# A change to a kernel

A Trainium2 kernel in raw Bass. Each change is traced through the code before it is run; then its result is given, and at the end why.

## The inputs

From the reference program:

~~~python
D_MODEL = 1024
BATCH = 1
SEQ = 256
DEPTH = 2
N_MIXERS = 2
SSM_EXPAND = 2
SSM_D_INNER = SSM_EXPAND * D_MODEL
SSM_HEADDIM = 64
SSM_N_HEADS = SSM_D_INNER // SSM_HEADDIM
SSM_N_GROUPS = 8
SSM_HEADS_PER_GROUP = SSM_N_HEADS // SSM_N_GROUPS
SSM_D_STATE = 128
SSM_CONV_K = 4
SSM_CHUNK = 128
SSM_CONV_DIM = SSM_D_INNER + 2 * SSM_N_GROUPS * SSM_D_STATE
SSM_IN_DIM = SSM_D_INNER + SSM_CONV_DIM + SSM_N_HEADS
ATTN_HEAD_DIM = 64
ATTN_N_HEADS = D_MODEL // (2 * ATTN_HEAD_DIM)
ATTN_V_DIM = 2 * ATTN_HEAD_DIM
ATTN_QKV_DIM = 3 * D_MODEL
ROT_DIM = ATTN_HEAD_DIM // 4
ROPE_THETA = 500000.0
Q_BLOCK = 128
MOE_GROUPS = 4
MOE_EXPERTS_PER_GROUP = 8
MOE_N_EXPERTS = MOE_GROUPS * MOE_EXPERTS_PER_GROUP
MOE_TOP_K = 2
MOE_D_FF = 512
MOE_BLOCK = 128
DEEPNORM_ALPHA = (2 * DEPTH) ** 0.25
DEEPNORM_BETA = (8 * DEPTH) ** -0.25
NORM_EPS = 1e-5
N_SSM_LAYERS = (DEPTH + N_MIXERS - 1) // N_MIXERS
N_ATTN_LAYERS = DEPTH // N_MIXERS
N_META = 16
EXPAND = 2
BLOCK = 128
def setup_inputs(seed=0):
    out = dict(first_inputs(seed))
    for name, value in second_inputs(seed + 1).items():
        if name != "x":
            out[name + "_2"] = value
    return out
def setup_inputs(seed=0):
    import zlib
    import numpy as np
    out = dict(_drawn_inputs(seed))
    spreads = {}
    factors = {'ssm_d': 5.437,
     'ssm_norm_w': 3.256,
     'attn_lam_k2': 3.53,
     'attn_subln_w': 5.825,
     'norm_g_2': 6.636,
     'mla_g_q_lat_2': 8.0,
     'mla_g_kv_lat_2': 8.0,
     'mla_g_qn_2': 8.0,
     'mla_g_kn_2': 8.0,
     'swa_g_qn_2': 8.0,
     'swa_g_kn_2': 8.0,
     'swa_sink_2': 8.0,
     'lru_b_a_2': 64.0,
     'lru_b_x_2': 63.924,
     'lru_conv_b_2': 8.0}
    for name, (base, spread) in spreads.items():
        noise = np.random.default_rng([zlib.crc32(name.encode()), seed]).standard_normal(out[name].shape)
        drawn = base * np.exp(spread * noise) if base else spread * noise
        out[name] = jnp.asarray(drawn.astype(out[name].dtype))
    for name, factor in factors.items():
        out[name] = (out[name] * factor).astype(out[name].dtype)
    return out
~~~

## The kernel

This version passes the check below. Parts that the changes do not touch are left out, as marked.

~~~python
import itertools
import math
from contextlib import ExitStack
import numpy as np
import concourse.bass as bass
from concourse import mybir
ALU = mybir.AluOpType
ACT = mybir.ActivationFunctionType
AXX = mybir.AxisListType.X
F32 = mybir.dt.float32
BF16 = mybir.dt.bfloat16
I32 = mybir.dt.int32
U32 = mybir.dt.uint32
U16 = mybir.dt.uint16
NSLOT = 8
# ... lines 16 to 41 left out
class Sig:
    def __init__(self, sem, keys, after=None):
        self.sem, self.keys, self.raised, self.after = sem, list(keys), 0, after
        at = after.end if after else 0
        self.value = {k: at + i + 1 for i, k in enumerate(self.keys)}
        self.end = at + len(self.keys)
    def __call__(self, *key):
        return self.sem, self.value[key]
    def up(self, *key):
        assert self.keys[self.raised] == key, (self.keys[self.raised], key)
        assert not self.after or self.after.raised == len(self.after.keys)
        self.raised += 1
        return self.sem, 1
class Steps:
    def __init__(self, sem):
        self.sem, self.n = sem, 0
    def __call__(self):
        return self.sem, self.n
    def up(self):
        self.n += 1
        return self.sem, 1
class Banks:
    def __init__(self, banks):
        self.banks, self.i, self.gone, self.at = list(banks), 0, {}, {}
    def take(self, key, gone):
        b = self.banks[self.i % len(self.banks)]
        self.i += 1
        before, self.gone[id(b)], self.at[key] = self.gone.get(id(b)), gone, b
        return b, before
    def skip(self, n):
        self.i += n
    def hold(self, key):
        b = self.banks.pop(self.i % len(self.banks))
        self.at[key] = b
        return b, self.gone.get(id(b))
# ... lines 77 to 79 left out
    def give(self, b, gone):
        self.banks.append(b)
        self.gone[id(b)] = gone
# ... lines 83 to 91 left out
def area(t, at, shape):
    n = int(np.prod(shape))
    ap = t[:, at:at + n]
    if len(shape) == 2:
        ap = ap.rearrange("p (a b) -> p a b", a=shape[0])
    elif len(shape) == 3:
        ap = ap.rearrange("p (a b c) -> p a b c", a=shape[0], b=shape[1])
    elif len(shape) == 4:
        ap = ap.rearrange("p (a b c d) -> p a b c d", a=shape[0], b=shape[1], c=shape[2])
    return ap
# ... lines 102 to 110 left out
def build(nc, A, out):
    ctx = ExitStack()
    with ctx:
        def sb(name, shape, dt=F32):
            return ctx.enter_context(nc.sbuf_tensor(name, shape, dt))
        def sem(name):
            return ctx.enter_context(nc.semaphore(name))
        def sig(name, *ranges):
            return Sig(sem(name), each(*ranges))
        def then(before, *ranges):
            return Sig(before.sem, each(*ranges), before)
        ps = [ctx.enter_context(nc.psum_tensor(f"ps{i}", [128, 512], F32)) for i in range(8)]
        ring_t = sb("ring", [128, NSLOT, 4096])
# ... lines 124 to 138 left out
        xT, hm = xl[:, 0:3072].rearrange("p (k t) -> p k t", k=8), xl[:, 3072:4096]
# ... lines 140 to 152 left out
        def kview(k, n, n0=0, w=None):
            return lambda v: v[:, 0:k * n].rearrange("p (k n) -> p k n", k=k)[:, :, n0:n0 + (w or n)]
        def src(w, r0, r1, c0, c1):
            return w[r0:r1, c0:c1].rearrange("(k p) n -> p k n", p=128)
        def project(e, bout, lhs, rhs, ks, start=True, stop=True):
# ... lines 158 to 161 left out
        G8, U8, H8 = range(8), range(8), range(8)
# ... lines 163 to 168 left out
        turned = Sig(sem("turned"), [(s, t, n) for s in ("m0", "f0", "m1") for t in range(2) for n in range(2)])
        xT_in = Sig(sem("xT_in"), turned.keys)
        ln_var, ln_rs = Sig(sem("ln_var"), NORMS), Sig(sem("ln_rs"), NORMS)
        ln_out = Sig(sem("ln_out"), [k + (i,) for k in NORMS for i in range(2)])
# ... lines 173 to 179 left out
        mm_z, zs_in, cs_in = sig("mm_z", G8), sig("zs_in", G8), sig("cs_in", G8)
        tr_x, mm_cb, xd_in, Bl_in = sig("tr_x", G8), sig("mm_cb", G8), sig("xd_in", G8), sig("Bl_in", G8)
        mm_seg, acT_in, dec_d = sig("mm_seg", range(2)), sig("acT_in", range(1)), sig("dec_d", G8, range(2))
        rows_out, rows_in = sem("rows_out"), [sem("rows_in0"), sem("rows_in1")]
        x_in, first_in = [sem("x_in"), rows_out], [sem("first_in"), small_in]
        dec_e, dec_in = sig("dec_e", G8, range(2)), sig("dec_in", G8)
# ... lines 186 to 188 left out
        y_norm, tr_y, ygT_in = sig("y_norm", G8), sig("tr_y", G8), sig("ygT_in", G8)
# ... lines 190 to 193 left out
        listed, tabled = sig("listed", L2, (-1, 0, 1) + tuple(range(2, NE // 2, 2))), then(acum_mm, L2)
        hb1_in, rest_in, hb2_in, hb3_in = (sig(n, L2) for n in ("hb1_in", "rest_in", "hb2_in", "hb3_in"))
        slot_mm, swt_in = sig("slot_mm", L2, P16), sig("swt_in", L2, P16)
        yh = Sig(sem("yh"), [(l, p, n) for l, p, n in each(L2, P16, range(2)) if n or p < NE // 2 - 1])
        gat_mm, xg0, xg1 = sig("gat_mm", L2, P16, range(2)), sig("xg0", L2, P16), sig("xg1", L2, P16)
        silu_in, hs_in = sig("silu_in", L2, P16), sig("hs_in", L2, P16)
        gate_mm = Sig(sem("gate_mm"), [(l, p, a) for l, p in each(L2, P16) for a in ((-1, 0, 1) if p == 1 else (0, 1))])
# ... lines 201 to 203 left out
        last_mm = Sig(sem("last_mm"), [(l, n, t) for l, t, n in each(L2, range(2), range(2))])
        gained = then(conv, L2, ("w", 0, 1))
        tail_in, aside_in = first_in[0], sem("aside_in")
        x_pe, x_dve, x_act, x_dma = sem("x_pe"), sem("x_dve"), sem("x_act"), sem("x_dma")
# ... lines 208 to 219 stand in the diff
        p_in, pT_mm, pT_in, av_mm, av_in = (sig(n, H8) for n in ("p_in", "pT_mm", "pT_in", "av_mm", "av_in"))
        sl_var, sl_rs, sl_in = (sig(n, range(2), range(2)) for n in ("sl_var", "sl_rs", "sl_in"))
        oT_mm, oT_in = sig("oT_mm", range(2), range(2)), sig("oT_in", range(2), range(2))
        ao_mm = sig("ao_mm", range(2), range(2), range(2))
        spl_abs, spl_ln = then(dt_abs, range(1)), then(dt_ln, range(1))
        ZR = [(0, 2), (0, 0), (0, 1), (1, 2), (1, 0), (1, 1)]
        z_sq, z_var, z_rs = Sig(y_sq.sem, ZR, y_sq), Sig(y_var.sem, ZR, y_var), Sig(sem("z_rs"), ZR)
        mz_in, mzT_in = then(ygT_in, range(1)), then(cs_in, range(1))
        mx_in = then(mzT_in, range(1))
        z_in = Sig(y_norm.sem, ZR[1:], y_norm)
        z_mm = Sig(tr_y.sem, [k + (n,) for k in ZR for n in range(2 if k[0] or k[1] < 2 else 1)], tr_y)
        zT_in = Sig(gated.sem, [k + (n,) for k in ZR[1:] for n in range(2)], gated)
        lat_mm = Sig(out_mm.sem, each((2, 0, 1), range(2)), out_mm)
        lat_in, lat_m = then(mz_in, range(2), range(2)), then(off_in, (0, 1))
        kp_in, hm_zero = then(dtA_in, range(1)), then(sl_rs, range(1))
        cleared = then(hm_zero, range(1))
        padded = then(cleared, range(1))
        l_sq, l_var, l_rs, l_in = (sig(n, (2, 0, 1)) for n in ("l_sq", "l_var", "l_rs", "l_in"))
        LT = [(0, 0), (0, 1), (0, 2), (1, 0), (1, 1)]
        lT_mm, lT_in = Sig(sem("lT_mm"), LT), Sig(sem("lT_in"), LT)
        rz_mm, rz_in = then(mm_S, range(2)), then(sc_max, range(2))
        eg_mm, eg_in = then(rz_mm, range(16)), then(expa_e, range(16))
        PQ = [(u, t) for u in U8 for t in range(2 if 0 < u < 4 else 3)]
        pq_mm, pk_mm = Sig(mm_y.sem, PQ, mm_y), Sig(mm_off.sem, [k for k in PQ if k[0] < 5], mm_off)
        pq_in = Sig(sem("pq_in"), [(u, t) for u in U8 for t in range(2 if u else 3)])
        pk_in = Sig(sem("pk_in"), [k for k in pq_in.keys if k[0] < 5])
        pq_m, pk_m, kp_u = then(dte_d, range(4, 8)), then(e_sub, (4,)), sig("kp_u", range(4))
        NR = [(0, 0), (1, 0)] + [x for u in range(1, 8) for x in ([(0, u), (1, u)] if u <= 4 else [(0, u)])]
        nr_sq, nr_var, nr_rs, nr_in = (Sig(sem(n), NR) for n in ("nr_sq", "nr_var", "nr_rs", "nr_in"))
        TU = [(i, u, j) for i, u in NR for j in range(3 if u < 4 else 2)]
# ... lines 250 to 256 stand in the diff
        tp_a = sig("tp_a", U8, range(2), range(3))
        ev_mm, ev_in, mv_in = sig("ev_mm", U8, range(2)), sig("ev_in", U8, range(2)), then(acT_in, range(4))
        EO = [(0, 8, 0, 0), (0, 8, 1, 0), (0, 0, 2, 0)] + [
            (0, 8, 0, 1), (0, 8, 1, 1), (0, 8, 2, 0)] + [
            (1, k, t, 0) for k in (0, 8) for t in ((2, 0, 1) if k else (1, 2))]
        eo_mm = Sig(sem("eo_mm"), EO)
        eo_in = Sig(sem("eo_in"), [(0, 0), (0, 1), (0, 2), (1, 2), (1, 0), (1, 1)])
# ... lines 264 to 272 stand in the diff
                self.sems = [sem(f"slot{i}") for i in range(NSLOT)] + [rows_in[0]]
                self.arrived, self.gone, self.chunks = [0] * NSLOT + [16 * 3], [None] * (NSLOT + 1), {}
                self.order = list(range(NSLOT + 1))
            def add(self, key, pieces, gone, slots=NSLOT):
                s = next(x for x in self.order if x < slots)
                self.last(s)
                self.arrived[s] += 16 * pieces
                self.chunks[key] = (s, self.arrived[s], self.gone[s])
                self.gone[s] = gone
# ... lines 282 to 284 left out
            def view(self, *key):
                s = self.chunks[key][0]
                return xl[:, :] if s == NSLOT else ring_t[:, s, :]
# ... lines 288 to 290 left out
            def before(self, *key):
                return self.chunks[key][2]
        ring = Ring()
        AHEAD = [[("qkv", 0, 0), ("qkv", 0, 1), ("qkv", 0, 2), ("qkv", 1, 2), ("qkv", 1, 0)],
# ... lines 295 to 302 left out
        def ring_moe(l):
            ring.last(NSLOT)
            ring.order.insert(6, ring.order.pop())
            ring.gone[NSLOT] = qkv_mm(1, 2, 1) if l else mm_z(7)
            for p in P16:
                for name, done in (("mg", gate_mm), ("mu", up_mm), ("md", dn_mm)):
                    for a in range(2):
                        if (name, p, a) not in ASIDE:
                            ring.add((name, l, p, a), 2 if (name, p, a) == PARTED or (name, l, p, a) == EARLY else 1,
                                     done(l, p, a), NSLOT + 1)
# ... lines 313 to 319 stand in the diff
        for x in (NSLOT - 1, ring.chunks["ao", 0][0], ring.chunks["ao", 1][0]):
            ring.last(x)
        ring_moe(1)
        E = NSLOT - 2
# ... lines 324 to 351 left out
        t1, t2 = m(2, 32), m(2, 32)
# ... lines 353 to 366 left out
        mx, mi, s4, mxg, shift = m(2, 8), m(2, 8), m(2, 8), m(2, 8), m(40)
# ... lines 368 to 371 left out
        S = m(2, 2, 128)
# ... lines 373 to 382 left out
        ys, hb = area(big, 0, (1024,)), big[:, 1024:4096].bitcast(BF16).rearrange("p (i t n) -> p i t n", i=3, t=2)
# ... lines 384 to 391 left out
        gx, hx, hTx = area(big, 2048, (512,)), area(big, 2560, (512,)), area(big, 3072, (4, 128))
# ... lines 393 to 397 left out
        m = Arena(work, 7680)
        qs, ks_, vs_ = m(2, 512), m(2, 512), [m(2, 512), m(2, 512)]
        ae = [m(2, 384), m(2, 384)]
        aT, osb = [m(3, 128), m(3, 128)], m(4, 2, 128)
# ... lines 402 to 407 stand in the diff
        s2 = [m(3, 2), m(3, 2)]
        mxn, sm, esk = [m(3), m(3)], [m(3), m(3)], m(3)
        spl, sp2, sp3 = m(32), m(32), m(32)
        zt = [area(work, 4608 + t * 1024, (1024,)) for t in range(3)]
        xTu = [area(work, 4608 + t * 1024, (8, 128)) for t in range(2)]
        zdiag = [area(work, 6656 + t * 128, (128,)) for t in range(2)]
        zjunk = [area(big, 1024 + i * 512, (512,)) for i in range(4)]
# ... lines 415 to 417 left out
        lat, junk = area(work, m.at, (3, 704)), area(work, m.at + 2112, (384,))
# ... lines 419 to 421 left out
        tail = ring_t[:, NSLOT - 2:NSLOT, :].rearrange("p s n -> p (s n)")
# ... lines 423 to 435 left out
        rr, tu, hf = [m(2, 2, 272), m(2, 2, 272)], m(2, 2, 272), m(2, 2, 272)
# ... lines 437 to 446 left out
        ab, eb, ob = Banks(ps), Banks(ps), Banks(ps)
# ... lines 448 to 455 left out
        def tensor_in(e, g, part):
# ... lines 457 to 480 left out
            else:
                if j == 0:
                    e.wait_ge(*zs_in(g - 1))
# ... lines 484 to 501 left out
        def tensor_scan(e, g, part):
            i = g % 2
            BT, CT = cs[:, i, 2, :], cs[:, i, 3, :]
            if part == 0:
                e.wait_ge(*cs_in(g))
                if g:
                    e.wait_ge(*yv_in(g - 1))
                    e.wait_ge(*dec_in(g - 1))
# ... lines 510 to 519 left out
            elif part == 1:
                if g == 0:
                    e.wait_ge(consts, 48)
                    e.wait_ge(*dte_d(0))
                    e.wait_ge(*zs_in(0))
                    for t in range(2):
# ... lines 526 to 531 left out
                        last.then_inc(*mm_seg.up(t))
                e.wait_ge(*xd_in(g))
                e.wait_ge(*Bl_in(g))
# ... lines 535 to 537 left out
            elif part == 2:
                e.wait_ge(*dec_in(g))
# ... lines 540 to 555 left out
        def tensor_out(e, k0, t, n):
# ... lines 557 to 560 left out
            if k0 == 0 and t == 1:
                e.wait_ge(*(zs_in(7) if n == 0 else dec_d(7, 1)))
# ... lines 563 to 567 left out
        def tensor_router(e, l, bank, turn, idle):
# ... lines 569 to 571 left out
            for t in range(2):
                for n in range(2):
                    e.wait_ge(*(gained(l, n) if t else ln_out(s, t, n)))
                    tensor_turn(e, s, t, n, turn[n])
                if t == 0:
                    e.wait_ge(*gained(l, "w"))
                    e.matmul(bank[0][:, 128:168], ones[:, :], wsum, start=True, stop=True)
                for n in range(2):
                    e.wait_ge(*xT_in(s, t, n))
# ... lines 581 to 589 left out
        def tensor_ranks(e, l, bank, counts, idle, spent=None):
# ... lines 591 to 598 left out
            e.matmul(bank[:, 32:64], triS, mk[:, 1, :], start=False, stop=True).then_inc(*rank_mm.up(l, 1))
# ... lines 600 to 656 left out
        def tensor_hidden(e, l, p):
# ... lines 658 to 668 left out
            for name, b, done in (("mg", gate_b, gate_mm), ("mu", up_b, up_mm)):
# ... lines 670 to 677 left out
                for a in range(2):
# ... lines 679 to 692 left out
                    for k in range(4):
                        if (name, p, k) == ("mg", 2, 2):
                            e.wait_ge(*xg1(l, 2 + a))
                        if (name, p, a, k) == ("mg", 1, 0, 2):
                            last.then_inc(*done.up(l, 1, -1))
# ... lines 698 to 700 left out
                    last.then_inc(*done.up(l, p, a))
# ... lines 702 to 788 left out
        X_PE = [(t, what) for t in range(2) for what in ("u", "T", "d0", "d1")]
        X_DVE = [(t, what) for t in range(2) for what in ("x", "h", "hT")] + [(2, "shift"), (2, "back")]
        X_ACT = [(t,) for t in range(2)]
# ... lines 792 to 848 left out
        def scalar_crowded(e, l, i, x):
            xp, xd, xa = Sig(x_pe, X_PE), Sig(x_dve, X_DVE), Sig(x_act, X_ACT)
            for t in range(2):
# ... lines 852 to 854 left out
                e.activation(gx, ps[0][:, :], ACT.Silu).then_inc(*xa.up(t))
        def vector_crowded(e, l, i, x):
            xp, xd, xa = Sig(x_pe, X_PE), Sig(x_dve, X_DVE), Sig(x_act, X_ACT)
            for t in range(2):
                e.wait_ge(*xa(t))
# ... lines 860 to 875 left out
        def tensor_qkv(e, hg, w, t, ks=range(8)):
            if t == 0 and ks[0] == 0:
                e.wait_ge(*ring("qkv", hg, w))
            if ks[0] == 0:
                b, gone = ab.take(("qkv", hg, w, t), qkv_in(hg, w, t))
                if gone:
                    e.wait_ge(*gone)
            wv = kview(8, 512)(ring.view("qkv", hg, w))
            last = project(e, ab["qkv", hg, w, t][:, :], lambda k: xT[:, k, t * 128:(t + 1) * 128],
# ... lines 885 to 890 stand in the diff
            for hp in range(2):
                b, gone = ab.take(("qkT", hg, w, hp), qkT_in(hg, w, hp))
                if gone:
                    e.wait_ge(*gone)
                for j in range(2):
                    for t in range(2):
                        last = e.transpose(b[:, j * 256 + t * 128:j * 256 + t * 128 + 128],
                                           s[:, t, (2 * hp + j) * 128:(2 * hp + j + 1) * 128], ident)
                last.then_inc(*qkT_mm.up(hg, w, hp))
        def tensor_scores(e, hd):
            hg, hh = hd // 4, hd % 4
            bb = []
            for c in range(2):
                b, gone = ab.take(("sc", hd, c), sc_exp(hd, c))
                if gone:
                    e.wait_ge(*gone)
                if hd == 0 and c == 0:
                    tensor_warm(e, b, 4)
                e.matmul(b[:, 0:384], identb, cB[:, 5:8, :].rearrange("p a b -> p (a b)"), start=True, stop=True)
                bb.append(b)
            e.wait_ge(*qkT_in(hg, 0, 1))
            e.wait_ge(*qkT_in(hg, 1, 1))
            for q0, k1 in ((0, 128), (128, 256)):
                for c, b in enumerate(bb):
                    pr = slice(64 * c, 64 * c + 64)
                    last = e.matmul(b[:, q0:q0 + k1], qT[hg][pr, hh, q0:q0 + 128], kT[hg][pr, hh, 0:k1], start=False,
                                    stop=True, skip_group_check=True)
                    if q0:
                        last.then_inc(*sc_mm.up(hd, c))
        def tensor_turn_p(e, hd):
            e.wait_ge(*p_in(hd))
            b, gone = ab.take(("pT", hd), pT_in(hd))
            if gone:
                e.wait_ge(*gone)
            for kt in range(3):
                last = e.transpose(b[:, kt * 128:(kt + 1) * 128], ae[hd % 2][:, 0, kt * 128:(kt + 1) * 128], ident)
            last.then_inc(*pT_mm.up(hd))
        def tensor_values(e, hd):
            hg, hh = hd // 4, hd % 4
            b, gone = ab.take(("av", hd), av_in(hd))
            if gone:
                e.wait_ge(*gone)
            e.wait_ge(*pT_in(hd))
            e.wait_ge(*qkv_in(hg, 2, 1))
            v = vs_[hg][:, :, hh * 128:(hh + 1) * 128]
            e.matmul(b[:, 0:128], aT[hd % 2][:, 0, :], v[:, 0, :], start=True, stop=True)
            e.matmul(b[:, 128:256], aT[hd % 2][:, 1, :], v[:, 0, :], start=True, stop=False)
            e.matmul(b[:, 128:256], aT[hd % 2][:, 2, :], v[:, 1, :], start=False, stop=True).then_inc(*av_mm.up(hd))
# ... lines 939 to 963 left out
        def tensor_attention(e):
            for t in range(2):
                if t == 0:
                    tensor_warm(e, row_b[0], 12)
                for n in range(2):
                    e.wait_ge(*ln_out("f0", t, n))
                    tensor_turn(e, "f0", t, n, ps[4 * t + n])
                if t == 0:
                    for n in range(2):
                        e.wait_ge(*xT_in("f0", 0, n))
# ... lines 974 to 976 left out
            e.wait_ge(*lp_in(0))
            e.matmul(ps[7][:, 0:2], ones[:, :], lp, start=True, stop=True).then_inc(*lam_mm.up(0))
            ab.gone[id(ps[7])] = lam_e(0)
            e.wait_ge(*xT_in("f0", 1, 1))
# ... lines 981 to 1006 stand in the diff
            for hd in (4, 5, 6):
                tensor_scores(e, hd + 1)
                tensor_turn_p(e, hd)
                tensor_attn_out(e, 0, (hd - 4) // 2, (hd - 4) % 2)
# ... lines 1011 to 1024 left out
        def meta_proj(e, b, lhs, rhs, ks, cols, start=True, stop=True):
# ... lines 1026 to 1079 left out
        def tensor_rows(e, name, u, wv, cols, evict, evict_m, done):
            for t in range(3):
# ... lines 1082 to 1088 left out
                last.then_inc(*done.up(u, t))
# ... lines 1090 to 1189 left out
        def tensor_even_scores(e, u, j):
# ... lines 1191 to 1195 left out
            for t in range(2):
# ... lines 1197 to 1201 left out
                e.matmul(b[:, far], identb, swm[:, t, far], start=False, stop=True,
                         skip_group_check=True).then_inc(*es_mm.up(u, j, t))
# ... lines 1204 to 1261 left out
        def tensor_even_out(e, n, k0, t, part=None, between=0):
# ... lines 1263 to 1275 left out
            first, final = k0 == 0 and ks[0] == 0, k0 == 8 and ks[-1] == 7
# ... lines 1277 to 1395 left out
        def tensor_odd_first(e, name, c0, c1):
            e.wait_ge(*ring("ow", 0))
            wv = kview(8, 512)(ring.view("ow", 0))
            done, gone_in, skip = (oc_mm, oc_in, 0) if name == "oc" else (og_mm, og_in, 16)
# ... lines 1400 to 1419 left out
        def tensor_odd_gate(e, cb):
            wv = kview(8, 512)(ring.view("ow", cb))
            for j in range(2):
# ... lines 1423 to 1425 left out
                project(e, b[:, 0:256], lambda k: wv[:, k, 256 + j * 128:256 + (j + 1) * 128],
                        lambda k: xT[:, k, 16:272], range(8)).then_inc(*og_mm.up(cb, j))
        def tensor_odd_gates(e, cb):
# ... lines 1429 to 1431 left out
            e.wait_ge(*oc_in(cb, 1))
# ... lines 1433 to 1439 left out
        def tensor_odd_out(e, k0, k1, n):
            c0 = k0 // 8 * 8
            e.wait_ge(*ring("oo", c0, n))
            if n == 0:
                e.wait_ge(*y_in(k1 // 2 - 1))
# ... lines 1445 to 1515 left out
        def scalar_turned(e, s, t, n, bank):
            e.wait_ge(*turned(s, t, n))
            e.copy((xR if s[0] == "m" else xT)[:, 4 * n:4 * n + 4, t * 128:(t + 1) * 128],
                   bank[:, :].rearrange("p (k t) -> p k t", k=4)).then_inc(*xT_in.up(s, t, n))
# ... lines 1520 to 1526 left out
        def scalar_z(e, g):
# ... lines 1528 to 1530 left out
            e.activation(zs[:, g % 2].rearrange("p t n -> p (t n)"), ps[7][:, :], ACT.Silu).then_inc(*zs_in.up(g))
# ... lines 1532 to 1534 left out
        def scalar_mamba(e):
# ... lines 1536 to 1539 left out
            e.activation(t1, t1, ACT.Exp, scale=-1.0).then_inc(*as_.up())
            e.wait_ge(*as_())
            e.activation(t2, t1, ACT.Ln, bias=1.0).then_inc(*dt_ln.up(0))
            e.wait_ge(*mm_z(0))
            e.activation(zs[:, 0, 0], ps[7][:, 0:256], ACT.Silu).then_inc(*as_.up())
            e.activation(zs[:, 0, 1], ps[5][:, 0:256], ACT.Silu).then_inc(*zs_in.up(0))
# ... lines 1546 to 1550 left out
            for g in range(8):
# ... lines 1552 to 1554 left out
                e.copy(Bl, ps[1][:, 0:128]).then_inc(*Bl_in.up(g))
                for t in range(2):
                    e.wait_ge(*dec_d(g, t))
# ... lines 1558 to 1567 left out
                e.copy(S0, ps[6][:, 0:256]).then_inc(*S0_in.up(g))
# ... lines 1569 to 1584 left out
        def scalar_mixed(e, l, turn):
# ... lines 1586 to 1596 left out
            e.activation(s4[:, :, 4], s4[:, :, 3], ACT.Exp).then_inc(*e_exp.up(l))
# ... lines 1598 to 1608 left out
        def scalar_moe(e, l):
            e.wait_ge(*ln_out(f"m{l}", 1, 1))
            e.copy(hb[:, 0], h[:, 0:2, :]).then_inc(*hb1_in.up(l))
            scalar_gathered(e, l, 0)
            for p in P16:
# ... lines 1614 to 1620 left out
                e.copy(hT, th_b[:, :].rearrange("p (f s) -> p f s", f=4)).then_inc(*hT_in.up(l, p))
# ... lines 1622 to 1637 left out
                if p == 0:
                    e.wait_ge(*rest_in(l))
                    e.copy(hb[:, 1], rest).then_inc(*hb2_in.up(l))
                if p == 1:
                    scalar_gathered(e, l, 2)
                    scalar_gathered(e, l, 3)
                if p == 2:
                    scalar_gathered(e, l, 4)
            crowded(e, l, scalar_crowded, x_act, X_ACT, x_go_act, v)
# ... lines 1647 to 1652 stand in the diff
                e.copy((qT, kT)[w][hg][:, 2 * hp:2 * hp + 2, :],
                       ab["qkT", hg, w, hp][:, :].rearrange("p (j t) -> p j t", j=2)).then_inc(*qkT_in.up(hg, w, hp))
        HALF = (slice(0, 128), slice(128, 384))
        def scalar_scores(e, hd):
            i = hd % 2
            e.wait_ge(*sc_max(hd))
            for c in range(2):
                b = ab["sc", hd, c]
                e.activation(ae[i][:, c, 0:128], b[:, 0:128], ACT.Exp, bias=mxs[i][:, c, 0:1], scale=64 ** -0.5,
                             accum_out=sums[i][:, c, 0:1]).then_inc(*as_.up())
                e.activation(ae[i][:, c, 128:384], b[:, 128:384], ACT.Exp, bias=mxs[i][:, c, 1:2], scale=64 ** -0.5,
                             accum_out=sums[i][:, c, 1:2]).then_inc(*sc_exp.up(hd, c))
        def scalar_turned_p(e, hd):
            e.wait_ge(*pT_mm(hd))
            e.copy(aT[hd % 2], ab["pT", hd][:, 0:384].rearrange("p (a b) -> p a b", a=3)).then_inc(*pT_in.up(hd))
        def scalar_values(e, hd):
            b = ab["av", hd]
            e.wait_ge(*av_mm(hd))
            e.copy(osb[:, hd % 4], b[:, 0:256].rearrange("p (t e) -> p t e", t=2)).then_inc(*as_.up())
            e.wait_ge(*as_())
            e.activation(b[:, 0:128], b[:, 0:128], ACT.Square, accum_out=ss[:, hd % 4, 0:1]).then_inc(*as_.up())
            e.activation(b[:, 128:256], b[:, 128:256], ACT.Square, accum_out=ss[:, hd % 4, 1:2]).then_inc(*av_in.up(hd))
# ... lines 1675 to 1679 left out
        def scalar_attention(e):
            for n in range(2):
                scalar_turned(e, "f0", 0, n, ps[n])
            scalar_qkv(e, 0, 0, 0)
            for n in range(2):
                scalar_turned(e, "f0", 1, n, ps[4 + n])
            e.wait_ge(*ln_out("f0", 1, 1))
# ... lines 1687 to 1692 left out
            scalar_qkv(e, 0, 2, 0)
            e.wait_ge(*lam_mm(0))
            e.activation(lam[:, 0:2], ps[7][:, 0:2], ACT.Exp).then_inc(*lam_e.up(0))
            for w in range(3):
                scalar_qkv(e, 0, w, 1)
# ... lines 1698 to 1720 stand in the diff
                scalar_turned_p(e, hd)
                scalar_scores(e, hd + 1)
                scalar_values(e, hd)
            scalar_turned_p(e, 7)
# ... lines 1725 to 1736 left out
        def scalar_proj_q(e, u, rows=(0, 1, 2)):
            for t in rows[0:3 if u == 0 else 2]:
                e.wait_ge(*pq_mm(u, t))
                b = eb["pq", u, t]
                if u < 4:
                    e.copy(UQ[:, t, :, :], b[:, 0:384].rearrange("p (j d) -> p j d", j=2)).then_inc(*pq_in.up(u, t))
                else:
                    e.copy(UQ[:, t, :, 0:128], two(b, 0)).then_inc(*pq_in.up(u, t))
        def scalar_proj_kv(e, u):
            for t in range(2 if u else 3):
# ... lines 1747 to 1749 left out
                e.copy(UK[:, t, :, 0:128], kv4[:, :, 0:128] if u < 4 else two(b, 0)).then_inc(*as_.up())
                e.copy(VM if t == 2 else vb[u % 2][:, t, :, :], kv4[:, :, 128:256] if u < 4 else two(b, 256)).then_inc(*pk_in.up(u, t))
# ... lines 1752 to 1764 left out
        def scalar_turned_unit(e, i, u):
            N, RR, M = ((QN, QR, QM), (KN, KR, KM))[i]
            n = 256 if 0 < u < 4 else 272
            for j in range(3 if u < 4 else 2):
                e.wait_ge(*tu_mm(i, u, j))
                b, to = eb["tu", i, u, j], N[u % 2][:, j, :] if j < 2 else RR[u % 2]
                if u == 0:
                    e.copy(M[:, j, :, :], b[:, 256:384].rearrange("p (u t) -> p u t", u=4)[:, :, 0:16]).then_inc(*as_.up())
                if i and j == 1 and 0 < u < 4:
                    e.wait_ge(*tu_in(1, 0, 2))
                    e.copy(N[u % 2][:, :, 256:272], M[:, 0:2, u, :]).then_inc(*as_.up())
                if i and j == 2 and 0 < u:
                    e.copy(RR[u % 2][:, 256:272], M[:, 2, u, :]).then_inc(*as_.up())
                e.copy(to[:, 0:n], b[:, 0:n]).then_inc(*tu_in.up(i, u, j))
# ... lines 1779 to 1787 left out
        def scalar_even_turned_p(e, u, j):
            for kt in range(3):
                r, nk = (mrows(j), 16) if kt == 2 else (slice(0, 128), 128)
                e.wait_ge(*tp_mm(u, j, kt))
                e.copy(pt[j][r, kt, :], eb["tp", u, j, kt][0:nk, 0:272]).then_inc(*tp_a.up(u, j, kt))
# ... lines 1793 to 1803 left out
        def scalar_even(e):
            e.copy(xT[:, :, 256:272], mzT[:, :, :]).then_inc(*mx_in.up(0))
# ... lines 1806 to 1888 left out
        def scalar_odd_gate(e, cb):
            if cb > 1:
                e.wait_ge(*y_in(cb - 2))
            for j in range(2):
                e.wait_ge(*og_mm(cb, j))
                e.activation(sgt[cb % 2][:, j, 16:272], eb["og", cb, j][:, 0:256], ACT.Silu).then_inc(*og_in.up(cb, j))
        def scalar_root(e, cb):
            e.wait_ge(*sq_in(cb))
            e.activation(tt[cb % 2], tt[cb % 2], ACT.Sqrt).then_inc(*rt_in.up(cb))
        def scalar_odd(e):
            scalar_odd_gate(e, 0)
            for cb in range(8):
                i = cb % 2
                if cb > 1:
                    e.wait_ge(*b_in(cb - 2))
                for x, (ki, j, r) in enumerate(each(range(2), range(2), range(2))):
                    e.wait_ge(*lr_mm(cb, x))
                    e.activation((rr, ii)[ki][i][:, j, r, 16 * r:272], eb["lr", cb, x][:, 16 * r:272], ACT.Sigmoid,
                                 bias=C(("ba", "bx")[ki], 16 * r + 2 * cb + j)).then_inc(*lr_in.up(cb, x))
                e.wait_ge(*lr_in(cb, 3))
                if cb > 1:
                    e.wait_ge(*y_in(cb - 2))
                for dst, scale, done in ((tt[i], spl, lt_in), (aa[i], sp3, la_in)):
                    for j, r in each(range(2), range(2)):
# ... lines 1913 to 1915 left out
                        a.then_inc(*(done.up(cb) if j and r else as_.up()))
# ... lines 1917 to 2057 left out
        def vector_ln_gain(e, s, t):
            e.wait_ge(ln_in, 16 * {"m0": 1, "f0": 3, "m1": 4, "f1": 6}[s])
            for n, c_ in enumerate((slice(0, 512), slice(512, 1024))):
                e.scalar_tensor_tensor(out=h[:, t, c_], in0=macc[t][n][:, :] if s[0] == "f" else h[:, t, c_],
                                       scalar=mv[:, t, 0:1], in1=lnb[:, 0, c_],
                                       op0=ALU.subtract, op1=ALU.mult).then_inc(*vs.up())
# ... lines 2064 to 2073 left out
        def vector_ln_mixed(e, l, acc, done):
# ... lines 2075 to 2078 left out
            e.tensor_reduce(wsum, w8.rearrange("p k n -> p n k"), AXX, ALU.add).then_inc(*gained.up(l, "w"))
# ... lines 2080 to 2085 left out
            for n in range(2):
                c_ = slice(512 * n, 512 * n + 512)
                e.scalar_tensor_tensor(out=h[:, 1, c_], in0=h[:, 1, c_], scalar=mv[:, 1, 0:1], in1=lnb[:, 0, c_],
                                       op0=ALU.subtract, op1=ALU.mult).then_inc(*gained.up(l, n))
# ... lines 2090 to 2094 left out
        def vector_route(e, l, bank):
            iota, ingroup = R("iota")[:, 0:32], R("ingroup")
            for t in range(2):
# ... lines 2098 to 2100 left out
                if t == 0:
                    e.tensor_copy(shift, bank[0][:, 128:168]).then_inc(*vs.up())
# ... lines 2103 to 2125 left out
                if t == 0:
                    e.tensor_scalar(gl[:, 0, 0:4], lg[:, 0:4], mxg[:, 0, 0:1], None, ALU.subtract).then_inc(*vs.up())
        def vector_subs(e, l):
            e.tensor_scalar(gl[:, 1, 0:4], gl[:, 1, 0:4], mxg[:, 1, 0:1], None, ALU.subtract).then_inc(*g_sub.up(l))
            e.tensor_tensor(s4[:, :, 3], mx[:, :, 1], mx[:, :, 0], ALU.subtract).then_inc(*e_sub.up(l))
        def vector_gates(e, l):
            e.wait_ge(*g_exp(l))
            e.tensor_reduce(s4[:, :, 1], gl[:, :, 0:4], AXX, ALU.add).then_inc(*vs.up())
# ... lines 2134 to 2138 left out
            e.reciprocal(s4[:, :, 6], s4[:, :, 5]).then_inc(*vs.up())
            e.wait_ge(*vs())
            e.tensor_tensor(s4[:, :, 7], s4[:, :, 6], s4[:, :, 4], ALU.mult).then_inc(*vs.up())
            e.tensor_tensor(wg, wg, bc(s4[:, :, 6], 2, 32), ALU.mult).then_inc(*vs.up())
            e.wait_ge(*vs())
            e.tensor_tensor(oh, oh, bc(s4[:, :, 7], 2, 32), ALU.mult).then_inc(*vs.up())
# ... lines 2145 to 2147 left out
        def vector_rank(e, l, t):
# ... lines 2149 to 2151 left out
            e.tensor_scalar(rk[:, t, :], rk[:, t, :], 1.0, None, ALU.subtract).then_inc(*ranked.up(l, t))
# ... lines 2153 to 2162 left out
        def vector_table(e, l):
# ... lines 2164 to 2172 left out
            e.tensor_tensor(tmp, wg, tab[:, :, :, 1], ALU.subtract).then_inc(*vs.up())
# ... lines 2174 to 2176 left out
            e.tensor_tensor(tab[:, :, :, 3], tmp, tab[:, :, :, 2], ALU.subtract).then_inc(*tabled.up(l))
# ... lines 2178 to 2185 left out
        def vector_rows(e, l, p, n):
# ... lines 2187 to 2195 left out
            e.scalar_tensor_tensor(out=hs, in0=row_b[n][:, :], scalar=wsl[:, p % 2:p % 2 + 1], in1=ypart(0, n),
                                   op0=ALU.mult, op1=ALU.subtract).then_inc(*vs.up())
# ... lines 2198 to 2200 left out
            e.tensor_tensor(ypart(2, n), hs, ypart(1, n), ALU.subtract).then_inc(*(ys1 if n else ys0).up(l, p))
# ... lines 2202 to 2205 left out
        def vector_moe(e, l):
# ... lines 2207 to 2226 left out
            for p in P16:
# ... lines 2228 to 2257 left out
                if p == 0:
                    e.wait_ge(*hb1_in(l))
                    e.wait_ge(*dn_mm(l, 0, 1))
                    e.tensor_tensor(rest, h[:, 0:2, :], hb[:, 0], ALU.subtract).then_inc(*rest_in.up(l))
                    e.wait_ge(*hb2_in(l))
                    e.wait_ge(*rest_in(l))
                    e.tensor_tensor(hb[:, 2], rest, hb[:, 1], ALU.subtract).then_inc(*hb3_in.up(l))
# ... lines 2265 to 2267 left out
        C2 = float((np.array([TP - C1], np.float32).view(np.uint32) & np.uint32(0xFFFFF000)).view(np.float32)[0])
# ... lines 2269 to 2271 left out
        def vector_wrap(e, i):
# ... lines 2273 to 2276 left out
            e.tensor_scalar(a2, a2, MG, None, ALU.subtract).then_inc(*vs.up())
# ... lines 2278 to 2280 left out
            e.wait_ge(*vs())
            e.tensor_scalar(ang, ang, PI, -PI, ALU.min, ALU.max).then_inc(*ang_in.up(i))
        def vector_rope(e, hg, w):
            v4 = (qs, ks_)[w].rearrange("p t (c d) -> p t c d", c=8)
# ... lines 2285 to 2294 stand in the diff
            e.tensor_tensor(u[3], r1, sb_, ALU.mult).then_inc(*vs.up())
# ... lines 2296 to 2301 stand in the diff
        def vector_largest_score(e, hd):
            i = hd % 2
            for c in range(2):
                b = ab["sc", hd, c]
# ... lines 2306 to 2310 left out
        def vector_shares(e, hd):
# ... lines 2312 to 2317 left out
            for t in range(2):
                p0, p1 = ae[i][:, 0, HALF[t]], ae[i][:, 1, HALF[t]]
# ... lines 2320 to 2323 left out
        def vector_attention(e):
            for t in range(2):
                vector_ln_sum(e, "f0", t, lambda t, n: last_mm(0, n, t))
# ... lines 2327 to 2337 left out
            vector_wrap(e, 1)
            e.wait_ge(*lam_e(0))
            e.tensor_tensor(lam[:, 2:3], lam[:, 1:2], lam[:, 0:1], ALU.subtract).then_inc(*vs.up())
            e.wait_ge(*vs())
# ... lines 2342 to 2353 stand in the diff
            vector_subln(e, 0, 0)
            vector_subln(e, 0, 1)
            vector_shares(e, 4)
            vector_scores(e, 5)
            vector_scores(e, 6)
# ... lines 2359 to 2374 left out
        def vector_meta_sum(e, x, dst, parts, done):
            for j, part in enumerate(parts):
# ... lines 2377 to 2382 left out
                a.then_inc(*(done if done and j == 3 else vs.up()))
# ... lines 2384 to 2405 left out
        def vector_latent_var(e, t):
            e.wait_ge(*l_sq(t))
            e.tensor_scalar(s2[0][:, t, :], s2[0][:, t, :], EPS2, None, ALU.add).then_inc(*l_var.up(t))
        def vector_latent(e, t):
# ... lines 2410 to 2414 left out
            for u in (range(4) if t == 2 else range(1)):
                r, to = (slice(0, 16), mrows(u)) if t == 2 else (slice(0, 128), slice(0, 128))
                e.tensor_copy(kp[to, t, :], lat[r, t, 640:704]).then_inc(*(kp_in.up(0) if t == 1 else vs.up()))
# ... lines 2418 to 2420 left out
        def vector_norm(e, i, u, between=()):
# ... lines 2422 to 2453 left out
            e.tensor_tensor(x1, v[0], v[1], ALU.subtract).then_inc(*vs.up())
# ... lines 2455 to 2507 left out
        def vector_even(e):
            def done(t, n):
# ... lines 2510 to 2735 left out
        def sync_aside(e, w, gone, halves=(0, 1)):
# ... lines 2737 to 2965 left out
    I = {k: np.asarray(v) for k, v in inputs.items()}
# ... lines 2967 to 2977 left out
~~~

## The check

Each version is built for the chip and then run in the instruction-level simulator with its race detector on. The run must end, and the outputs must be finite and agree with the reference within bounds. A version can fail by a data race, a semaphore race, a deadlock, NaN or inf, wrong values, a read of memory that it has not written, or a refusal by the build. The simulator fills memory that was never written with NaN and refuses most reads of bytes that still belong to an earlier tile.

## Change 1, to the kernel above

~~~diff
--- before.py
+++ after.py
@@ -208,12 +208,14 @@
         x_arrived, x_go_pe, x_go_act, x_go_sp = sem("x_arrived"), sem("x_go_pe"), sem("x_go_act"), sem("x_go_sp")
         ang_in, trig = sig("ang_in", range(2)), sig("trig", range(2))
         lp_in, lam_mm, lam_e = (sig(n, range(1)) for n in ("lp_in", "lam_mm", "lam_e"))
-        QKV = [(0, w, t) for t in range(2) for w in range(3)] + [(1, 2, 0)] + [
-            (1, w, t) for w in range(2) for t in range(2)] + [(1, 2, 1)]
+        QKV = [(0, w, t) for t in range(2) for w in range(3)] + [(1, 2, 0), (1, 2, 1)]
+        qk_mm = then(mm_seg, ("p1", "p5", "p2", "p6", "p3", "p7", "p4"))
+        qk_copied = then(zs_in, ("r11", "r22", "r12", "r21"))
+        qk_mix = then(xd_in, ("s1", "s2", "s3", "s4", "t1", "t3", "t2", "t4", "c11", "c12", "c22", "c21"))
         QKV_LOADS = [(0, 0), (0, 1), (0, 2), (1, 2), (1, 0), (1, 1)]
         qkv_mm, qkv_in = Sig(sem("qkv_mm"), QKV), Sig(sem("qkv_in"), QKV)
-        roped = sig("roped", range(2), range(2))
-        TQK = [(0, 0), (0, 1), (1, 0), (1, 1)]
+        TQK = [(0, 0), (0, 1), (1, 1), (1, 0)]
+        roped = Sig(sem("roped"), TQK)
         qkT_mm = Sig(sem("qkT_mm"), [k + (i,) for k in TQK for i in range(2)])
         qkT_in = Sig(sem("qkT_in"), qkT_mm.keys)
         sc_mm, sc_max, sc_exp = sig("sc_mm", H8, range(2)), sig("sc_max", H8), sig("sc_exp", H8, range(2))
@@ -250,7 +252,7 @@
         tu_mm, tu_in = Sig(sem("tu_mm"), TU), Sig(sem("tu_in"), TU)
         PAIRED = ((0, 0), (1, 0), (0, 1), (1, 1))
         es_mm = Sig(mm_seg.sem, [(u, *x) for u in range(4) for x in PAIRED + ((0, 2),)] + [
-            (u, j, t) for u in range(4, 8) for j in range(2) for t in range(2 if j else 3)], mm_seg)
+            (u, j, t) for u in range(4, 8) for j in range(2) for t in range(2 if j else 3)], qk_mm)
         es_exp = then(nega_e, U8, range(2), range(3))
         es_max, sk_exp, ep_in = sig("es_max", U8, range(2)), sig("sk_exp", range(4, 8), range(2)), sig("ep_in", U8, range(2))
         tp_mm = sig("tp_mm", U8, range(2), range(3))
@@ -264,9 +266,9 @@
         oc_mm, og_mm, lr_mm = then(mm_conv, G8, range(2)), then(mm_z, G8, range(2)), then(tr_x, G8, G8)
         OUT = ((0, 0, 0, 512), (0, 1, 0, 512), (1, 0, 0, 512), (1, 1, 0, 256), (1, 1, 256, 256))
         oo_mm = Sig(mm_cb.sem, [(k, n, t, c) for k in (0, 8) for n, t, c, _ in OUT], mm_cb)
-        oc_in, sq_in, b_in, y_in = then(gained, G8, range(2)), then(xd_in, G8), then(dec_d, G8), then(dec_in, G8)
+        oc_in, sq_in, b_in, y_in = then(gained, G8, range(2)), then(qk_mix, G8), then(dec_d, G8), then(dec_in, G8)
         oo_in = Sig(yv_in.sem, [x[0:3] for x in OUT], yv_in)
-        og_in, lr_in, lt_in = then(zs_in, G8, range(2)), then(mx_in, G8, G8), then(Bl_in, G8)
+        og_in, lr_in, lt_in = then(qk_copied, G8, range(2)), then(mx_in, G8, G8), then(Bl_in, G8)
         la_in, rt_in, ix_in = then(dec_e, G8), then(S0_in, G8), then(y_rs, G8)
         class Ring:
             def __init__(self):
@@ -313,7 +315,8 @@
         ring_moe(0)
         assert ring.before(*PARTED[:1], 0, *PARTED[1:]) == gate_mm(0, 1, 0)
         for hg, w in QKV_LOADS:
-            ring.add(("qkv", hg, w), 1, qkv_mm(hg, w, 1), NSLOT - 1)
+            ring.add(("qkv", hg, w), 1, qkv_mm(hg, w, 1) if hg == 0 or w == 2 else qk_mm("p7" if w else "p4"), NSLOT - 1)
+        ring.add(("qksum",), 0, qk_mm("p7"), NSLOT - 1)
         ring.add(("ao", 0), 1, ao_mm(0, 1, 1), NSLOT - 1)
         ring.add(("ao", 1), 1, ao_mm(1, 1, 1), NSLOT - 1)
         ring.gone[NSLOT - 1] = sc_mm(7, 1)
@@ -402,6 +405,12 @@
         oT = area(big, 0, (8, 256))
         qT = [area(big, 2048, (4, 256)), area(big, 3072, (4, 256))]
         kT = [area(ring_t[:, NSLOT - 1, :], i * 1024, (4, 256)) for i in range(2)]
+        xsum = [area(ring.view("qksum"), 512 * i, (4, 128)) for i in range(4)]
+        qksum = area(ring.view("qksum"), 2048, (4, 512))
+        def xa(t, hf):
+            return xT[:, hf:8:2, t * 128:(t + 1) * 128]
+        def wqk(hf, n):
+            return kview(8, 512)(ring.view("qkv", 1, n))[:, hf:8:2, :]
         m = Arena(small, 704)
         m(32)
         zss, zrs = m(3, 2), m(4)
@@ -885,6 +894,36 @@
                            lambda k: wv[:, k, :], ks, start=ks[0] == 0, stop=ks[-1] == 7)
             if ks[-1] == 7:
                 last.then_inc(*qkv_mm.up(hg, w, t))
+        def tensor_qk_mix(e, name):
+            lhs, rhs = {
+                "p1": (xa(0, 0), wqk(0, 0)), "p5": (xsum[0], qksum), "p2": (xa(0, 1), wqk(1, 0)), "p6": (xsum[1], wqk(0, 0)),
+                "p3": (xsum[3], wqk(1, 1)), "p7": (xsum[2], wqk(0, 1)), "p4": (xa(1, 1), wqk(1, 0))}[name]
+            bank = {"p1": "a", "p6": "a", "p7": "a", "p5": "f", "p3": "f", "p2": "c", "p4": "e"}[name]
+            first = name in ("p1", "p5", "p2", "p4")
+            if first:
+                last_read = {"f": "c12", "c": "c11", "e": "c21"}
+                b, gone = ab.hold(("qk", "a")) if bank == "a" else ab.take(("qk", bank), qk_mix(last_read[bank]))
+                if gone:
+                    e.wait_ge(*gone)
+            if name == "p1":
+                e.wait_ge(*ring("qkv", 1, 0))
+            elif name == "p5":
+                e.wait_ge(*qk_mix("t1"))
+            elif name == "p6":
+                e.wait_ge(*qk_mix("t2"))
+                e.wait_ge(*qk_copied("r11"))
+            elif name == "p3":
+                e.wait_ge(*qk_copied("r22"))
+            elif name == "p7":
+                e.wait_ge(*qk_copied("r12"))
+            elif name == "p4":
+                e.wait_ge(*qk_mix("t4"))
+            for k in range(4):
+                last = e.matmul(ab["qk", bank][:, :], lhs[:, k, :], rhs[:, k, :], start=first and k == 0, stop=k == 3,
+                                skip_group_check=True)
+            last.then_inc(*qk_mm.up(name))
+            if name == "p7":
+                ab.give(ab["qk", "a"], qk_mix("c22"))
         def tensor_turn_qk(e, hg, w):
             s = (qs, ks_)[w]
             e.wait_ge(*roped(hg, w))
@@ -981,26 +1020,32 @@
             for w in range(3):
                 tensor_qkv(e, 0, w, 1)
             tensor_qkv(e, 1, 2, 0)
+            tensor_qk_mix(e, "p1")
             tensor_turn_qk(e, 0, 0)
             tensor_turn_qk(e, 0, 1)
             tensor_scores(e, 0)
             tensor_scores(e, 1)
-            tensor_qkv(e, 1, 0, 0)
+            tensor_qk_mix(e, "p5")
+            tensor_qk_mix(e, "p2")
             tensor_turn_p(e, 0)
-            tensor_qkv(e, 1, 0, 1)
+            tensor_qk_mix(e, "p6")
+            tensor_qk_mix(e, "p3")
             tensor_values(e, 0)
-            for hd in (1, 2):
-                tensor_scores(e, hd + 1)
-                tensor_turn_p(e, hd)
-                tensor_qkv(e, 1, 1, hd - 1)
-                tensor_values(e, hd)
+            tensor_scores(e, 2)
+            tensor_turn_p(e, 1)
+            tensor_qk_mix(e, "p7")
+            tensor_qk_mix(e, "p4")
+            tensor_values(e, 1)
+            tensor_scores(e, 3)
+            tensor_turn_p(e, 2)
+            tensor_qkv(e, 1, 2, 1, range(4))
+            tensor_values(e, 2)
             tensor_turn_p(e, 3)
-            tensor_qkv(e, 1, 2, 1, range(4))
+            tensor_qkv(e, 1, 2, 1, range(4, 8))
+            tensor_turn_qk(e, 1, 1)
             tensor_turn_qk(e, 1, 0)
-            tensor_turn_qk(e, 1, 1)
             tensor_values(e, 3)
             tensor_scores(e, 4)
-            tensor_qkv(e, 1, 2, 1, range(4, 8))
             ab.skip(1)
             tensor_subln(e, 0, 0)
             tensor_subln(e, 0, 1)
@@ -1647,6 +1692,9 @@
         def scalar_qkv(e, hg, w, t):
             e.wait_ge(*qkv_mm(hg, w, t))
             e.copy((qs, ks_, vs_[hg])[w][:, t, :], ab["qkv", hg, w, t][:, :]).then_inc(*qkv_in.up(hg, w, t))
+        def scalar_qk_copy(e, name, done, bank, to):
+            e.wait_ge(*qk_mm(done))
+            e.copy(to, ab["qk", bank][:, :]).then_inc(*qk_copied.up(name))
         def scalar_turned_qk(e, hg, w):
             for hp in range(2):
                 e.wait_ge(*qkT_mm(hg, w, hp))
@@ -1698,23 +1746,26 @@
             scalar_qkv(e, 1, 2, 0)
             scalar_turned_qk(e, 0, 0)
             scalar_turned_qk(e, 0, 1)
+            scalar_qk_copy(e, "r11", "p1", "a", qs[:, 0, :])
             scalar_scores(e, 0)
             scalar_scores(e, 1)
-            scalar_qkv(e, 1, 0, 0)
+            scalar_qk_copy(e, "r22", "p5", "f", ks_[:, 1, :])
             scalar_turned_p(e, 0)
-            scalar_qkv(e, 1, 0, 1)
+            scalar_qk_copy(e, "r12", "p6", "a", ks_[:, 0, :])
             scalar_values(e, 0)
-            for hd in (1, 2):
-                scalar_scores(e, hd + 1)
-                scalar_turned_p(e, hd)
-                scalar_qkv(e, 1, 1, hd - 1)
-                scalar_values(e, hd)
+            scalar_scores(e, 2)
+            scalar_turned_p(e, 1)
+            scalar_qk_copy(e, "r21", "p7", "a", qs[:, 1, :])
+            scalar_values(e, 1)
+            scalar_scores(e, 3)
+            scalar_turned_p(e, 2)
+            scalar_values(e, 2)
             scalar_turned_p(e, 3)
+            scalar_qkv(e, 1, 2, 1)
+            scalar_turned_qk(e, 1, 1)
             scalar_turned_qk(e, 1, 0)
-            scalar_turned_qk(e, 1, 1)
             scalar_values(e, 3)
             scalar_scores(e, 4)
-            scalar_qkv(e, 1, 2, 1)
             scalar_subln(e, 0, 0)
             scalar_subln(e, 0, 1)
             for hd in (4, 5, 6):
@@ -2285,10 +2336,13 @@
             r1, r2 = v4[:, :, :, 0:8], v4[:, :, :, 8:16]
             cb_, sb_ = bc(cosT, 2, 8), bc(sinT, 2, 8)
             u = [x.rearrange("p t (c d) -> p t c d", c=8) for x in u4]
-            e.wait_ge(*qkv_in(hg, w, 1))
+            if hg:
+                e.wait_ge(*qk_mix("c22" if w else "c21"))
+            else:
+                e.wait_ge(*qkv_in(hg, w, 1))
             e.wait_ge(*trig(1))
             if hg or w:
-                e.wait_ge(*(roped(hg, 0) if w else roped(0, 1)))
+                e.wait_ge(*((roped(0, 1) if w else roped(1, 1)) if hg else roped(0, 0)))
             e.tensor_tensor(u[0], r1, cb_, ALU.mult).then_inc(*vs.up())
             e.tensor_tensor(u[1], r2, sb_, ALU.mult).then_inc(*vs.up())
             e.tensor_tensor(u[2], r2, cb_, ALU.mult).then_inc(*vs.up())
@@ -2296,6 +2350,27 @@
             e.wait_ge(*vs())
             e.tensor_tensor(r1, u[0], u[1], ALU.subtract).then_inc(*vs.up())
             e.tensor_tensor(r2, u[2], u[3], ALU.add).then_inc(*roped.up(hg, w))
+        def vector_qk_sums(e):
+            e.wait_ge(*xT_in("f0", 1, 1))
+            e.wait_ge(*ring.before("qksum"))
+            e.tensor_tensor(xsum[0], xa(1, 0), xa(1, 1), ALU.add).then_inc(*qk_mix.up("s1"))
+            e.wait_ge(*qk_mix("s1"))
+            e.tensor_tensor(xsum[1], xsum[0], xa(0, 0), ALU.subtract).then_inc(*qk_mix.up("s2"))
+            e.tensor_tensor(xsum[2], xa(0, 0), xa(1, 0), ALU.subtract).then_inc(*qk_mix.up("s3"))
+            e.wait_ge(*qk_mix("s2"))
+            e.tensor_tensor(xsum[3], xa(0, 1), xsum[1], ALU.subtract).then_inc(*qk_mix.up("s4"))
+            e.wait_ge(*ring("qkv", 1, 0))
+            e.wait_ge(*ring("qkv", 1, 1))
+            e.tensor_tensor(qksum, wqk(0, 1), wqk(0, 0), ALU.subtract).then_inc(*qk_mix.up("t1"))
+            e.wait_ge(*qk_mix("t1"))
+            e.tensor_tensor(wqk(0, 1), wqk(1, 1), wqk(0, 1), ALU.subtract).then_inc(*qk_mix.up("t3"))
+            e.wait_ge(*qk_mix("t3"))
+            e.wait_ge(*qk_mm("p1"))
+            e.tensor_tensor(wqk(0, 0), wqk(0, 1), wqk(0, 0), ALU.add).then_inc(*qk_mix.up("t2"))
+        def vector_qk_add(e, name, done, copied, bank, x):
+            e.wait_ge(*qk_mm(done))
+            e.wait_ge(*qk_copied(copied))
+            e.tensor_tensor(x, x, ab["qk", bank][:, :], ALU.add).then_inc(*qk_mix.up(name))
         def vector_scores(e, hd):
             vector_largest_score(e, hd)
             vector_shares(e, hd)
@@ -2342,12 +2417,20 @@
             e.tensor_scalar(lam[:, 2:3], lam[:, 2:3], LI, None, ALU.subtract).then_inc(*vs.up())
             vector_rope(e, 0, 0)
             vector_rope(e, 0, 1)
+            vector_qk_sums(e)
             for hd in (0, 1):
                 vector_scores(e, hd)
+            e.wait_ge(*qk_mm("p2"))
+            e.wait_ge(*qk_mix("t2"))
+            e.tensor_tensor(wqk(1, 0), wqk(1, 0), wqk(0, 0), ALU.subtract).then_inc(*qk_mix.up("t4"))
+            vector_qk_add(e, "c11", "p2", "r11", "c", qs[:, 0, :])
             vector_scores(e, 2)
+            vector_qk_add(e, "c12", "p3", "r12", "f", ks_[:, 0, :])
+            vector_qk_add(e, "c22", "p7", "r21", "a", ks_[:, 1, :])
+            vector_rope(e, 1, 1)
+            vector_scores(e, 3)
+            vector_qk_add(e, "c21", "p4", "r21", "e", qs[:, 1, :])
             vector_rope(e, 1, 0)
-            vector_scores(e, 3)
-            vector_rope(e, 1, 1)
             vector_subln_var(e, 0, 0)
             vector_subln_var(e, 0, 1)
             vector_largest_score(e, 4)
~~~

### Trace

1. The diff, hunk by hunk.
- Signals: QKV loses the four (1, 0/1, t) keys. `qk_mm`, `qk_copied` and `qk_mix` are chained on the semaphores of `mm_seg`, `zs_in` and `xd_in`. TQK swaps (1,1) and (1,0), and `roped` follows it.
- `es_mm`, `sq_in` and `og_in` now chain after the new signals.
- Ring: new release signals for ("qkv",1,0/1), and a zero-piece chunk "qksum".
- Views: `xsum`, `qksum`, `xa`, `wqk`.
- PE: `tensor_qk_mix` and a new attention order with banks a, f, c, e.
- ScalarE: `scalar_qk_copy` and a new order.
- VectorE: rope waits, `vector_qk_sums`, `vector_qk_add` and a new order.

2. Algebra. Let A11=xa(0,0), A12=xa(0,1), A21=xa(1,0), A22=xa(1,1), and Bij=wqk(i-1,j-1). Then s1=A21+A22, s2=s1-A11, s3=A11-A21, s4=A12-s2. For the weights, t1=B12-B11, t3=B22-B12 (into B12), t2=t3+B11=B22-t1 (into B11), t4=B21-t2 (into B21), the negative of the usual T4.
- qs row 0: r11 copies P1, c11 adds P2=A12·B21. This is C11.
- Bank a after p6: P1+s2·t2=U2. r12 puts it in ks row 0.
- Bank f: P5=s1·t1, copied by r22 to ks row 1, then p3 adds s4·B22. c12 gives U2+P5+P3=C12.
- Bank a after p7: U3=U2+s3·t3. r21 copies it to qs row 1. c22 gives P5+U3=C22.
- c21 adds p4=A22·(B21-t2)=-P4, giving U3-P4=C21.
All four are right. Both operands slice `hf:8:2`, so contraction blocks 0,2,4,6 or 1,3,5,7 pair correctly.

3. Accumulation. p6, p7 and p3 have first=False, so k=0 uses start=False. By the Trainium skill's PSUM page, a matmul without `first_mm` adds where the bit is set, and another `first_mm` in that bank would clear it. Does another group enter a or f between? Bank a is popped by `hold` until `give` after p7. Bank f is taken at p5; before p3 come only the takes for c and ("pT",0), two of seven banks later in rotation. Neither returns to f.

4. Signal order against `up`'s assertion. PE raises p1, p5, p2, p6, p3, p7, p4, as listed. ScalarE raises r11, r22, r12, r21. VectorE raises s1..s4, t1, t3, t2, then t4, c11, c12, c22, c21. `roped` goes (0,0),(0,1),(1,1),(1,0), matching the calls and both turn orders. QKV ends (1,2,0),(1,2,1). `each` over a tuple of strings gives one-element keys, as `up(name)` does.

5. Chained semaphores. `mm_seg` is raised on PE, as is `es_mm`; `zs_in` on ScalarE, as is `og_in`. The raiser of `xd_in` is in left-out lines. `sq_in` formerly followed `xd_in` directly and now follows `qk_mix`, so numbering remains consecutive. No second chain on these three appears, and a second one would have duplicated the old values.

6. Weight hazards in place. Can t3 overwrite B12 before t1 reads it? It waits t1. t2 writes B11, which p1 reads: it waits `qk_mm("p1")` and t3. t4 writes B21, read by p2: it waits `qk_mm("p2")` and t2. p6 waits t2, whose count includes t3 and s2; p7 is later on PE. p4 waits t4. p3 reads B22 without its own load wait, but p5 waited t1, raised after VectorE waited both ring loads. Could t1's count be met without s3 or s4? Only five increments reach it, and t3 waits for it, so no.

7. Ring. Six qkv chunks plus "qksum" fill the seven slots below 7. `xsum` uses 4·512=2048 words and `qksum` 2048: 4096 exactly. VectorE waits `ring.before("qksum")` before writing. Release is p7, after p5, p6 and p3 on PE. Slot (1,1) also releases at p7 and slot (1,0) at p4, the last reads of each. "ao" 0 and 1 now reuse the slots of (0,0) and (0,1), released by qkv_mm(0,·,1). AHEAD[0] contains neither. The xl slot is released by `qkv_mm(1,2,1)`, issued after p4, and PE matmuls complete in order by the Trainium skill.

8. q/k staging. r11 overwrites qs row 0 while transposes may read it? ScalarE has already waited `qkT_mm(0,0,*)` in `scalar_turned_qk`. r22 and r12 likewise follow `qkT_mm(0,1,*)`. c11 waits r11; c12 waits r12; c22's r21 count covers r22. Rope(1,1) waits c22, which covers c12; rope(1,0) waits c21.

9. Banks. The starting index is in left-out lines; `ab.gone[id(ps[7])] = lam_e(0)` suggests seven takes from ps0 to ps6, then ps7 held. Under that start, qkT takes 0-3, scores 0 takes 4,5, scores 1 takes 6,0, f=1, c=2, pT0=3, av0=4, scores 2 takes 5,6, pT1=0. After `give`, length 8 and index 22 give e=ps6, waiting sc_exp(2,1). av1 takes ps7 and waits c22. Scores 3 takes 0 and 1, the latter waiting c12. pT2 takes 2, waiting c11. The second qkv take is ps3, av2 is 4, pT3 is 5, and turn (1,1) takes 6, waiting c21, and 7. Every reuse carries a wait. r21 and c22 both read bank a, and c22 waits r21, so no collision.

10. Cycles. p5 needs t1: VectorE gets there before scores 0, needing only loads, xT and old PE releases. t2 needs p1, ahead of the q/k transposes on PE. p6 needs r11 and t2; p3 needs r22; ScalarE reaches both after scores 1. p7 needs r12, placed before values 0. av1 needs c22, hence p7 and r21; ScalarE runs r21 after turned_p(1) and before values 1. VectorE's scores 2 needs nothing from p7 or p4. p4 needs t4, which needs p2. c21 needs p4 and precedes rope(1,0), needed by the last turn. ScalarE's wait for qkv(1,2,1) follows turned_p(3), as PE's second half follows turn_p(3). No cycle appears.

11. Step 9 continued: after the skip the index is 38, against 39 in the old order by the same count, so later takes shift one bank. `take` carries releases itself; hand-offs to fixed banks after attention are in left-out lines. The view function `xa` is shadowed only locally in the crowded functions.

12. Legality. The new adds have at most one PSUM input. All tiles start at partition 0 and are fp32. A one-level fast multiply in fp32 costs little accuracy.

13. Weighing: no printed line leads to a fault. The riskiest access is t4 overwriting B21 under p2 and feeding p4, closed by `e.wait_ge(*qk_mm("p2"))` and `e.wait_ge(*qk_mix("t4"))`. The remaining doubt is the one-bank shift and the raiser of `xd_in`. The forecast is a pass.

Verdict before the run: it passes the check (chance of passing: 82 in 100).

### Result

The version passed the check. It also gave the right result on a Trainium2 chip.

## Why change 1 passed

A near version failed with a data race:

~~~text
PsumBankConflict: PSUM bank conflict (core 0): DVE READ(ps7) and the earlier Activation READ(ps7) both use PSUM bank 7, partitions 0-31, and nothing orders them: the earlier instruction is Activation instruction #233 and engine DVE is only synchronized with Activation instructions through #231.
Prior Instruction I-11665 : ACT TensorCopy wait:S[mm_seg]>=8 out=[dt.float32@work_set+512:[[7680, 128], [1, 512]]] in=[dt.float32@ps7_set:[[512, 128], [1, 512]]]  update:S[zs_in]++1
[cut]
~~~

From that version to this one:

~~~diff
--- before.py
+++ after.py
@@ -2427,5 +2427,5 @@
             vector_scores(e, 2)
             vector_qk_add(e, "c12", "p3", "r12", "f", ks_[:, 0, :])
-            vector_qk_add(e, "c22", "p7", "r22", "a", ks_[:, 1, :])
+            vector_qk_add(e, "c22", "p7", "r21", "a", ks_[:, 1, :])
             vector_rope(e, 1, 1)
             vector_scores(e, 3)
~~~

The weak point is bank a. ScalarE copies it as `"r21", "p7", "a"`, and VectorE adds from it in `c22`. Both wait for `p7`, so that wait alone lets the two reads overlap. Here `vector_qk_add(e, "c22", "p7", "r21", "a", ks_[:, 1, :])` also waits for the copy, through `e.wait_ge(*qk_copied(copied))`.

The near version named `r22`. Counting `qk_mm` after the two `mm_seg` keys gives `p7` the value 8. That matches `S[mm_seg]>=8`, and output `work_set+512` is `qs[:, 1, :]`, so the prior instruction is `r21`. Counting after eight `zs_in` keys, `r22` is 10, `r12` is 11 and `r21` is 12. The wait for 10 therefore did not cover `r21`. Activation order was known only through #231, while the copy is #233.

The rule is in the message and in the Trainium skill's PSUM page: two engines may not use one bank and quadrant unordered, reads included. By that page, colliding reads can return wrong data on the chip. The near version on a chip: not run.

The trace in hindsight. The forecast was right. Step 9 decided it: "c22 waits r21, so no collision". Its assumed start index also places bank a in ps7, which the message confirms. Step 10 has a false phrase, "ScalarE reaches both after scores 1": `r11` is issued before `scalar_scores(e, 0)`, and only `r22` follows scores 1. No cycle results. Step 13 called t4 under p2 the riskiest access; that wait is needed, but the near run exposed the bank a reads instead. Step 5 rested on left-out lines for the raiser of `xd_in`, step 7 for `ring.last`, and steps 9 and 11 for the bank start and later hand-offs. The pass settles those doubts for the simulator; the chip run adds a right result.

To carry over. When a PSUM bank held across several partial products is read by two engines, check that the second reader waits for the first engine's read of that same product, not for an earlier count on the same semaphore.
